# A change to a kernel

A Trainium2 kernel in raw Bass for eight cores. Each change is traced through the code before it is run; then its result is given, and at the end why.

## The inputs

From the reference program:

~~~python
D_MODEL = 4096
BATCH = 1
SEQ = 8192
DEPTH = 1
HEAD_DIM = 128
N_Q_HEADS = D_MODEL // HEAD_DIM
N_KV_HEADS = max(N_Q_HEADS // 4, 1)
GROUP = N_Q_HEADS // N_KV_HEADS
ATTN_WIDTH = N_Q_HEADS * HEAD_DIM
KV_WIDTH = N_KV_HEADS * HEAD_DIM
WINDOW = 128
BLOCK = 128
ROPE_THETA = 500000.0
ROT_DIM = HEAD_DIM // 4
CONV_WIDTH = D_MODEL
CONV_K = 3
RMS_EPS = 1e-6
Q_END = ATTN_WIDTH
K_END = Q_END + KV_WIDTH
V_END = K_END + KV_WIDTH
AG_END = V_END + ATTN_WIDTH
CB_END = AG_END + CONV_WIDTH
CC_END = CB_END + CONV_WIDTH
CX_END = CC_END + CONV_WIDTH
CG_END = CX_END + CONV_WIDTH
MA_END = CG_END + D_MODEL
MB_END = MA_END + D_MODEL
IN_COLS = MB_END
kernel_name = "hybrid_gated_swa_shortconv_encoder"
def setup_inputs(seed: int = 0) -> dict:
    key = jax.random.key(seed)
    ks = jax.random.split(key, 12)
    f32 = jnp.float32
    x = jax.random.normal(ks[0], (BATCH, SEQ, D_MODEL), f32)
    norm_pre = 1.0 + 0.05 * jax.random.normal(ks[1], (DEPTH, D_MODEL), f32)
    w_in = jax.random.normal(ks[2], (DEPTH, D_MODEL, IN_COLS), f32) * D_MODEL ** -0.5
    b_merge = 0.1 * jax.random.normal(ks[3], (DEPTH, 2 * D_MODEL), f32)
    attn_sink = 0.5 * jax.random.normal(ks[4], (DEPTH, N_Q_HEADS), f32)
    conv_w = jax.random.normal(ks[5], (DEPTH, CONV_K, CONV_WIDTH), f32) * CONV_K ** -0.5
    conv_b = 0.05 * jax.random.normal(ks[6], (DEPTH, CONV_WIDTH), f32)
    w_attn_out = jax.random.normal(ks[7], (DEPTH, ATTN_WIDTH, D_MODEL), f32) * ATTN_WIDTH ** -0.5
    w_conv_out = jax.random.normal(ks[8], (DEPTH, CONV_WIDTH, D_MODEL), f32) * CONV_WIDTH ** -0.5
    w_out = jax.random.normal(ks[9], (DEPTH, D_MODEL, D_MODEL), f32) * D_MODEL ** -0.5
    norm_post = 1.0 + 0.05 * jax.random.normal(ks[10], (DEPTH, D_MODEL), f32)
    return {"x": x, "norm_pre": norm_pre, "w_in": w_in, "b_merge": b_merge,
            "attn_sink": attn_sink, "conv_w": conv_w, "conv_b": conv_b,
            "w_attn_out": w_attn_out, "w_conv_out": w_conv_out, "w_out": w_out,
            "norm_post": norm_post}
~~~

## The kernel

This version passes the check below. Parts that the changes do not touch are left out, as marked.

~~~python
import numpy as np
import ml_dtypes
from contextlib import ExitStack
import concourse.bass as bass
import concourse.mybir as mybir
from concourse.bass_utils import run_bass_kernel_spmd
F32 = mybir.dt.float32
BF16 = mybir.dt.bfloat16
AF = mybir.ActivationFunctionType
ALU = mybir.AluOpType
AX = mybir.AxisListType
D = 4096
S = 8192
NCORES = 8
TOK = S // NCORES
EXT = TOK + 256
KC = D // 128
HD = 128
NQH = 32
NKVH = 8
EPS = 1e-6
SCALE = HD ** -0.5
NSLOT = 4
T_Q = 0
T_K = 32
T_V = 40
T_AG = 48
# ... lines 28 to 31 left out
T_MA = 208
T_MB = 240
N_IN = 272
SB_CONST = 16512
SB_RING = SB_CONST + 6144
SB_X = SB_RING + NSLOT * 8192
SB_R = SB_X + KC * EXT * 2
SB_R2 = SB_R + KC * TOK * 2
SB_END = 229344
# ... lines 41 to 49 left out
        self.es = es
        self.esem = {e: Sem(es.enter_context(nc.semaphore("sq_" + e))) for e in COMPUTE}
        self.waited = {e: {} for e in ENGS}
        self.ops = {e: [] for e in ENGS}
    def new_sem(self, name):
        return Sem(self.es.enter_context(self.nc.semaphore(name)))
# ... lines 56 to 66 left out
    def op(self, eng, fn, waits=(), signal=True):
        w = self._waits(eng, waits)
        inc = None
        ticket = None
        if signal:
            s = self.esem[eng]
            s.count += 1
            inc = (s.h, 1)
            ticket = (s, s.count)
        self.ops[eng].append((fn, w, inc))
        return ticket
    def dma(self, eng, out, in_, dsem, waits=()):
        w = self._waits(eng, waits)
        dsem.count += 16
        self.ops[eng].append((lambda e: e.dma_start(out=out, in_=in_), w, (dsem.h, 16)))
        return (dsem, dsem.count)
    def wait_only(self, eng, waits):
        w = self._waits(eng, waits)
        if w:
            self.ops[eng].append((None, w, None))
    def done(self, *engs):
        return [(self.esem[e], self.esem[e].count) for e in engs if self.esem[e].count]
# ... lines 89 to 115 left out
class Ring:
    def __init__(self, cx, slots):
        self.cx = cx
        self.slots = slots
        self.lds = {e: [cx.new_sem("wld_%s%d" % (e, i)) for i in range(len(slots))] for e in ("pool", "sp")}
        self.free = [None] * len(slots)
        self.n = 0
    def load(self, src, eng="pool", waits=()):
        i = self.n % len(self.slots)
        self.n += 1
        t = self.cx.dma(eng, self.slots[i][:], src, self.lds[eng][i], waits=[self.free[i]] + list(waits))
        return i, t
def fl(*ts):
    o = []
    for t in ts:
        if isinstance(t, list):
            o.extend(fl(*t))
        elif t is not None:
            o.append(t)
    return o
def build_nc():
    nc = bass.Bass("TRN2", target_bir_lowering=False)
    din = lambda name, shape, dt=F32: nc.dram_tensor(name, shape, dt, kind="ExternalInput").ap()
    x_ext = din("x_ext", [EXT, D])
    w_in = din("w_in", [N_IN, 128, D])
    w_a = din("w_a", [KC, 128, D])
    w_b = din("w_b", [KC, 128, D])
    w_o = din("w_o", [KC, 128, D])
    bm_d = din("bm", [128, 64])
    sink_d = din("sinkb", [128, NQH])
    convw_d = din("convw", [128, 3 * KC])
    convb_d = din("convb", [128, KC])
# ... lines 148 to 160 stand in the diff
    wo_bf = dscr("wo_bf", [KC, 128, D], BF16)
    with ExitStack() as es:
        cx = Ctx(nc, es)
        at = lambda name, shape, dt, off: nc.alloc_sbuf_tensor_at(name, shape, dt, offset=off)
        cur = [SB_CONST]
        def const(name, shape, dt):
            n = shape[1] * (4 if dt == F32 else 2)
            t = at(name, shape, dt, cur[0])
            cur[0] += (n + 31) // 32 * 32
            assert cur[0] <= SB_RING
# ... lines 171 to 183 stand in the diff
        def region(base):
            pos = [base]
            def take(name, shape, dt):
                n = (4 if dt == F32 else 2)
                for s_ in shape[1:]:
                    n *= s_
                t = at(name, shape, dt, pos[0])
                pos[0] += (n + 31) // 32 * 32
                assert pos[0] <= SB_END, name
                return t
# ... lines 194 to 207 stand in the diff
        mas = [cx.new_sem("mas%d" % i) for i in range(2)]
        wsem = cx.new_sem("wocast")
        osem = [cx.new_sem("ost%d" % i) for i in range(8)]
        xrs = [cx.new_sem("xr%d" % i) for i in range(3)]
        hT = at("hT", [128, KC, EXT], BF16, SB_X)
        OWN2 = [(128, 512), (640, 512)]
# ... lines 214 to 216 left out
        def proj(src, rhs_fn, chunks, inter=None, every=4, kc_waits=None):
            si, lt = ring.load(src)
            wt = ring.slots[si][:].rearrange("p (k c) -> p k c", c=128)
            ticket = None
            for kc in range(KC):
                for ci, (tok0, n, bi) in enumerate(chunks):
                    waits = []
                    if kc == 0:
                        waits = fl(lt, bfree[bi])
                    if kc_waits is not None and ci == 0 and kc in kc_waits:
                        waits = waits + list(kc_waits[kc])
                    lastm = kc == KC - 1 and ci == len(chunks) - 1
                    fn = (lambda e, o=banks[bi][:, 0:n], l=wt[:, kc, :], r=rhs_fn(kc, tok0, n), s=(kc == 0), p=(kc == KC - 1):
                          e.matmul(o, l, r, start=s, stop=p))
                    ticket = cx.op("pe", fn, waits=waits, signal=lastm)
                if inter is not None and kc % every == every - 1 and kc != KC - 1:
                    next(inter, None)
            ring.free[si] = ticket
            return ticket
        P = region(SB_R)
        xt = [P("xt%d" % i, [128, D], F32) for i in range(2)]
        hnb = [P("hnb%d" % i, [128, D], BF16) for i in range(2)]
        junk = P("junk0", [128, D], BF16)
# ... lines 240 to 246 stand in the diff
        hn_free = [None, None]
        bbf = [banks[i][:].bitcast(BF16) for i in range(8)]
        junk_free = None
        for t in range(10):
            b = t % 2
            lt = cx.dma("sp", xt[b][:], x_ext[t * 128:(t + 1) * 128, :], xsem[b], waits=fl(xt_free[b]))
            t_sq = cx.op("act", lambda e, b=b, t=t: e.activation(junk[:], xt[b][:], AF.Square, accum_out=st[:, t:t + 1]),
                         waits=fl(lt, junk_free))
            junk_free = t_sq
            t1 = cx.op("dve", lambda e, t=t: e.tensor_scalar(st[:, 10 + t:11 + t], st[:, t:t + 1], 1.0 / D, EPS,
                                                              ALU.mult, ALU.add), waits=[t_sq])
            t2 = cx.op("act", lambda e, t=t: e.activation(st[:, 20 + t:21 + t], st[:, 10 + t:11 + t], AF.Sqrt),
                       waits=[t1])
            t3 = cx.op("dve", lambda e, t=t: e.reciprocal(st[:, 30 + t:31 + t], st[:, 20 + t:21 + t]), waits=[t2])
            t4 = cx.op("dve", lambda e, b=b, t=t: e.scalar_tensor_tensor(
                hnb[b][:], xt[b][:], st[:, 30 + t:31 + t], gbc[:], ALU.mult, ALU.mult),
                waits=fl(t3, lt, tgb, hn_free[b]))
            xt_free[b] = [t4, t_sq]
            tp = None
            for g in range(4):
                bi = b * 4 + g
                for i in range(8):
                    kc = g * 8 + i
                    tp = cx.op("pe", lambda e, bi=bi, i=i, b=b, kc=kc: e.transpose(
                        bbf[bi][:, i * 128:(i + 1) * 128], hnb[b][:, kc * 128:(kc + 1) * 128], identb[:]),
                        waits=fl(t4, ct, bfree[bi]) if i == 0 else (), signal=(i == 7))
                src = bbf[bi][:, :].rearrange("p (k d) -> p k d", d=128)
                dst = hT[:, g * 8:(g + 1) * 8, t * 128:(t + 1) * 128]
                if g % 2 == 0:
                    ev = cx.op("act", lambda e, src=src, dst=dst: e.activation(dst, src, AF.Copy), waits=[tp])
                else:
                    ev = cx.op("dve", lambda e, src=src, dst=dst: e.tensor_copy(dst, src), waits=[tp])
# ... lines 279 to 534 stand in the diff
        for q in range(8):
            lds.append(cx.dma("sp", agT[:, q * 4:(q + 1) * 4, :], ag_sp[q * 4:(q + 1) * 4].rearrange("j p t -> p j t"),
                              ldq[q], waits=fence))
        rhs_ag = lambda kc, tok0, n: agT[:, kc, tok0:tok0 + n]
        gA_ready = [None, None]
# ... lines 540 to 542 left out
        def emit_LA(j):
            pb = pair()
            tL = proj(w_in[T_MA + j], rhs_h, [(tok0, n, pb[i]) for i, (tok0, n) in enumerate(OWN2)])
            for i in range(2):
                ea = cx.op("act", lambda e, i=i, j=j, pb=pb: e.activation(
                    gA[j % 2][:, i * 512:(i + 1) * 512], banks[pb[i]][:, :], AF.Sigmoid, bias=bm[:, j:j + 1]),
                    waits=fl(tL, gA_free[j % 2]))
                bfree[pb[i]] = [ea]
            gA_ready[j % 2] = ea
        def emit_YA(j):
# ... lines 553 to 555 left out
            for i in range(2):
                vm = cx.op("dve", lambda e, i=i, j=j, pa=pa: e.tensor_tensor(
# ... lines 558 to 571 left out
        P = region(SB_R2)
# ... lines 573 to 578 left out
        fence = cx.done("act", "dve") + ma_spill[-2:]
        cx.wait_only("act", fence)
        cx.wait_only("dve", fence)
        PA = (0, 1, 2)
# ... lines 583 to 588 left out
        for c in range(KC):
# ... lines 590 to 601 left out
            a0 = cx.op("act", lambda e, c=c: e.activation(c0t[:], u[:, 1:1025], AF.Identity, bias=convb[:, c:c + 1],
                                                          scale=convw[:, KC + c:KC + c + 1]), waits=fl(ed, c2_free))
            v1 = cx.op("dve", lambda e, c=c: e.scalar_tensor_tensor(c0t[:], u[:, 0:1024], convw[:, c:c + 1], c0t[:],
                                                                     ALU.mult, ALU.add), waits=fl(a0, ed))
            v2 = cx.op("dve", lambda e, c=c: e.scalar_tensor_tensor(c2t[:], u[:, 2:1026],
                                                                     convw[:, 2 * KC + c:2 * KC + c + 1], c0t[:],
                                                                     ALU.mult, ALU.add), waits=fl(v1, tB_free))
            u_free = v2
            tBk = proj(w_in[T_CB + c], rhs_h, [(tok0, n, PA[i]) for i, (tok0, n) in enumerate(OWN2)])
            for i in range(2):
                vb = cx.op("dve", lambda e, i=i: e.tensor_tensor(tB[:, i * 512:(i + 1) * 512], banks[PA[i]][:, :],
# ... lines 613 to 617 left out
            for i in range(2):
                eg = cx.op("act", lambda e, i=i: e.activation(sgc[:, i * 512:(i + 1) * 512], banks[PB[i]][:, :],
                                                               AF.Silu), waits=fl(tG, tB_free))
                bfree[PB[i]] = [eg]
            tB_free = cx.op("dve", lambda e, c=c: e.tensor_tensor(cbT[:, c, :], tB[:], sgc[:], ALU.mult),
                            waits=fl(eg, vb))
# ... lines 624 to 645 stand in the diff
        tYb = P("tYb", [128, TOK], F32)
        rhs_cb = lambda kc, tok0, n: cbT[:, kc, tok0:tok0 + n]
        gld_free = [cb_done, cb_done]
        mld_free = [h_done, h_done]
        tYb_free = None
        m_done = None
        for j in range(KC):
            jb = j % 2
            pa = pair()
            lg = cx.dma("sp", gld[jb][:], gb_sp[j], gbs[jb], waits=fl(gb_spill[j], gld_free[jb]))
            lm = cx.dma("sp", mld[jb][:], ma_sp[j], mas[jb], waits=fl(ma_spill[j], mld_free[jb]))
            tY = proj(w_b[j], rhs_cb, [(tok0, n, pa[i]) for i, (tok0, n) in enumerate(OWNL)],
                      kc_waits={0: [cb_done]} if j == 0 else None)
            for i in range(2):
                vm = cx.op("dve", lambda e, i=i, jb=jb, pa=pa: e.tensor_tensor(
# ... lines 661 to 670 left out
        P = region(SB_R)
# ... lines 672 to 686 left out
        for half in range(2):
            for c in range(8):
# ... lines 689 to 763 left out
                else:
# ... lines 765 to 767 left out
                    ev = [evac(t) for t in range(4)]
# ... lines 769 to 772 left out
        cx.wait_only("sp", stores)
        cx.wait_only("pool", stores)
        cx.run()
        return nc
def _tiles(w, n):
    r, c = w.shape
    return np.ascontiguousarray(w.reshape(r // 128, 128, c // n, n).transpose(2, 1, 0, 3)).reshape(c // n, 128, r // 128 * n)
# ... lines 780 to 786 stand in the diff
    bm = np.ascontiguousarray(np.asarray(b_merge, f32).reshape(64, 128).T)
    sinkb = np.ascontiguousarray(np.broadcast_to(np.asarray(attn_sink, f32).reshape(1, NQH), (128, NQH)))
    cw = np.asarray(conv_w, f32).reshape(3, KC, 128)
    convw = np.ascontiguousarray(cw.transpose(2, 0, 1).reshape(128, 3 * KC))
    convb = np.ascontiguousarray(np.asarray(conv_b, f32).reshape(KC, 128).T)
# ... lines 792 to 808 stand in the diff
    xpad[128:128 + S] = x2
    in_maps = []
    for c in range(NCORES):
        pos = (np.arange(EXT, dtype=np.int64) + c * TOK - 128)
        posf = np.clip(pos, 0, S - 1).astype(f32)
# ... lines 814 to 829 stand in the diff
    in_maps = _host_prep(x, norm_pre, w_in, b_merge, attn_sink, conv_w, conv_b, w_attn_out, w_conv_out, w_out,
                         norm_post)
    nc = build_nc()
    res = run_bass_kernel_spmd(nc, in_maps, core_ids=list(range(NCORES)))
    outs = [np.asarray(r["out"], dtype=np.float32) for r in res.results]
    return np.concatenate(outs, axis=0).reshape(1, S, D)
~~~

## The check

Each version is built for the chip and then run in the instruction-level simulator with its race detector on. The run must end, and the outputs must be finite and agree with the reference within bounds. A version can fail by a data race, a semaphore race, a deadlock, NaN or inf, wrong values, a read of memory that it has not written, or a refusal by the build. The simulator fills memory that was never written with NaN and refuses most reads of bytes that still belong to an earlier tile. The race detector takes semaphore waits and drains, with what follows from them, as order. Queue order serves between TensorE's matmuls and transposes, except in the row-tile case below; on another engine it does not order a compute instruction's write after an earlier compute instruction's read, whatever the distance. It also counts as data races, when nothing orders them, two engines on one PSUM bank and 32-partition quadrant, reads included; two matmuls from different row tiles of one tiling mode into one bank and quadrant; and two Pool instructions in which different Q7 cores both read or both write the same 16 partitions, the cores being counted from each operand's start partition. A wait on an engine's compute instruction covers its earlier compute instructions. Most reads of SBUF or PSUM bytes last written under another tensor's name are refused, padding included.

## Change 1, to the kernel above

~~~diff
--- before.py
+++ after.py
@@ -148,13 +148,12 @@
     gpost_d = din("gpost", [128, D])
     gprebc_d = din("gprebc", [128, D])
     identb_d = din("identb", [128, 128], BF16)
-    onesb_d = din("onesb", [128, 128], BF16)
-    masks_d = din("masks", [128, 4 * 128], BF16)
-    rm_d = din("rmat", [128, 128])
-    cos_d = din("cosT", [32, EXT])
-    sin_d = din("sinT", [32, EXT])
+    masks_d = din("masks", [128, 3 * 512], BF16)
+    cos_d = din("cosT", [48, EXT])
+    sin_d = din("sinT", [48, EXT])
     out_d = nc.dram_tensor("out", [TOK, D], F32, kind="ExternalOutput").ap()
     dscr = lambda name, shape, dt: nc.dram_tensor(name, shape, dt, kind="Internal").ap()
+    sg_sp = dscr("sg_sp", [KC, 128, TOK], F32)
     ag_sp = dscr("ag_sp", [KC, 128, TOK], BF16)
     ma_sp = dscr("ma_sp", [KC, 128, TOK], F32)
     gb_sp = dscr("gb_sp", [KC, 128, TOK], F32)
@@ -171,13 +170,11 @@
             return t
         bm = const("bm_s", [128, 64], F32)
         sinkb = const("sink_s", [128, NQH], F32)
-        esink = const("esink_s", [128, NQH], F32)
         convw = const("convw_s", [128, 3 * KC], F32)
         convb = const("convb_s", [128, KC], F32)
         identb = const("identb_s", [128, 128], BF16)
-        onesb = const("onesb_s", [128, 128], BF16)
-        masks = const("masks_s", [128, 512], BF16)
-        rmat = const("rmat_s", [128, 128], F32)
+        sinks = const("sinks_s", [128, NQH], F32)
+        masks = const("masks_s", [128, 3 * 512], BF16)
         ssq = const("ssq_s", [128, 64], F32)
         rso = const("rso_s", [128, 32], F32)
         st = const("st_s", [128, 40], F32)
@@ -194,14 +191,16 @@
             return take
         slots = [at("wr%d" % i, [128, D], BF16, SB_RING + i * 8192) for i in range(NSLOT)]
         ring = Ring(cx, slots)
-        banks = [es.enter_context(nc.psum_tensor("bank%d" % i, [128, 512], F32)) for i in range(8)]
+        ps = es.enter_context(nc.psum_tensor("ps", [128, 4096], F32))
+        banks = [ps[:, i * 512:(i + 1) * 512] for i in range(8)]
         bfree = [[] for _ in range(8)]
         csem = cx.new_sem("const")
         xsem = [cx.new_sem("xld%d" % i) for i in range(2)]
         gsem = cx.new_sem("gprel")
         gsem2 = cx.new_sem("gpostl")
         tsem = cx.new_sem("tabs")
-        ksem = cx.new_sem("kswap")
+        sgs = [cx.new_sem("sgs%d" % i) for i in range(2)]
+        ags = [cx.new_sem("ags%d" % i) for i in range(2)]
         ldq = [cx.new_sem("ldq%d" % i) for i in range(8)]
         spl = [cx.new_sem("spl%d" % i) for i in range(2)]
         gbs = [cx.new_sem("gbs%d" % i) for i in range(2)]
@@ -240,7 +239,7 @@
         gbc = P("gbc", [128, D], F32)
         ct = None
         for (s_t, d_t) in [(bm, bm_d), (sinkb, sink_d), (convw, convw_d), (convb, convb_d), (identb, identb_d),
-                           (onesb, onesb_d), (masks, masks_d), (rmat, rm_d)]:
+                           (masks, masks_d)]:
             ct = cx.dma("sp", s_t[:], d_t, csem)
         tgb = cx.dma("sp", gbc[:], gprebc_d, gsem)
         xt_free = [None, None]
@@ -279,256 +278,273 @@
                 bfree[bi] = [ev]
             hn_free[b] = tp
         cx.wait_only("pe", fl(bfree))
-        P = region(SB_R)
-        kT = P("kT", [128, NKVH, EXT], BF16)
-        vtok = P("vtok", [128, 10, 1024], BF16)
-        cosT = P("cosT_s", [32, EXT], F32)
-        sinS = P("sinS_s", [32, EXT], F32)
-        att_base = SB_R + 2 * 20480 + 2 * EXT * 4
-        P = region(att_base)
-        k32 = P("k32", [32, EXT], F32)
-        ksw = P("ksw", [32, EXT], F32)
-        kt1 = P("kt1", [32, EXT], F32)
-        kt2 = P("kt2", [32, EXT], F32)
-        vT_sb = [P("vTsb%d" % i, [128, EXT], BF16) for i in range(2)]
-        fence = cx.done("pe", "act", "dve")
-        tc1 = cx.dma("sp", cosT[:], cos_d, tsem, waits=fence)
-        tc2 = cx.dma("sp", sinS[:], sin_d, tsem, waits=fence)
-        cx.wait_only("act", cx.done("dve"))
-        cx.wait_only("dve", cx.done("act"))
-        sets = [(0, 1, 2), (3, 4, 5)]
-        CH3 = [(0, 512), (512, 512), (1024, 256)]
-        pending = None
-        k_post = None
-        vsb_free = [None, None]
-        for ti in range(16):
-            isk = ti < 8
-            g = ti % 8
-            bs = sets[ti % 2]
-            tk = proj(w_in[(T_K if isk else T_V) + g], rhs_h, [(tok0, n, bs[i]) for i, (tok0, n) in enumerate(CH3)])
-            if pending is not None:
-                pending()
-                pending = None
-            if isk:
-                for i, (tok0, n) in enumerate(CH3):
-                    ea = cx.op("act", lambda e, g=g, i=i, tok0=tok0, n=n, bs=bs: e.activation(
-                        kT[:, g, tok0:tok0 + n], banks[bs[i]][:, 0:n], AF.Copy), waits=[tk])
-                    ed = cx.op("act", lambda e, i=i, tok0=tok0, n=n, bs=bs: e.activation(
-                        k32[0:32, tok0:tok0 + n], banks[bs[i]][0:32, 0:n], AF.Copy), waits=fl(tk, k_post))
-                    bfree[bs[i]] = [ed]
-                d1 = cx.dma("sp", ksw[0:16, :], k32[16:32, :], ksem, waits=fl(ed, k_post))
-                d2 = cx.dma("sp", ksw[16:32, :], k32[0:16, :], ksem, waits=fl(ed, k_post))
-                o1 = cx.op("dve", lambda e: e.tensor_tensor(kt1[:], k32[:], cosT[:], ALU.mult),
-                           waits=fl(ed, tc1, tc2, k_post))
-                o2 = cx.op("dve", lambda e: e.tensor_tensor(kt2[:], ksw[:], sinS[:], ALU.mult),
-                           waits=fl(d1, d2, tc2, k_post))
-                k_post = cx.op("dve", lambda e, g=g: e.tensor_tensor(kT[0:32, g, :], kt1[:], kt2[:], ALU.add),
-                               waits=[o1, o2, ea])
-            else:
-                vb = ti % 2
-                for i, (tok0, n) in enumerate(CH3):
-                    ea = cx.op("act", lambda e, vb=vb, i=i, tok0=tok0, n=n, bs=bs: e.activation(
-                        vT_sb[vb][:, tok0:tok0 + n], banks[bs[i]][:, 0:n], AF.Copy), waits=fl(tk, vsb_free[vb]))
-                    bfree[bs[i]] = [ea]
-                def post(g=g, vb=vb, ea=ea):
-                    for t in range(10):
-                        bi = 6 + t // 5
-                        tpt = cx.op("pe", lambda e, bi=bi, t=t, vb=vb: e.transpose(
-                            bbf[bi][:, (t % 5) * 128:(t % 5 + 1) * 128], vT_sb[vb][:, t * 128:(t + 1) * 128], identb[:]),
-                            waits=fl(ea, bfree[bi]) if t % 5 == 0 else (), signal=(t % 5 == 4))
-                        if t % 5 == 4:
-                            c1 = cx.op("dve", lambda e, g=g, bi=bi, t=t: e.tensor_copy(
-                                vtok[:, t - 4:t + 1, g * 128:(g + 1) * 128],
-                                bbf[bi][:, 0:640].rearrange("p (t d) -> p t d", d=128)), waits=[tpt])
-                            bfree[bi] = [c1]
-                    vsb_free[vb] = tpt
-                pending = post
-        pending()
-        P = region(att_base)
-        qT = [P("qT%d" % i, [128, TOK], BF16) for i in range(2)]
-        q32 = P("q32", [128, TOK], F32)
-        qsw = P("qsw", [32, TOK], F32)
-        sg = [P("sg%d" % i, [128, TOK], F32) for i in range(2)]
-        pT = [P("pT%d" % i, [128, 384], BF16) for i in range(3)]
-        sgt = P("sgt", [128, TOK], F32)
-        rden = P("rden", [128, 512], F32)
-        agf = P("agf", [128, 512], F32)
-        agout = [P("agout%d" % i, [128, TOK], BF16) for i in range(2)]
-        cx.wait_only("act", cx.done("dve", "pe"))
-        cx.wait_only("dve", cx.done("act", "pe"))
-        t_es = cx.op("act", lambda e: e.activation(esink[:], sinkb[:], AF.Exp), waits=[ct])
-        A = (0, 1)
-        B = (2, 3)
-        A_free = fl(bfree[0], bfree[1])
-        B_free = fl(bfree[2], bfree[3])
-        q_ready = [None, None]
-        q_free = [None, None]
-        sg_ready = [None, None]
-        sg_free = [None, None]
-        sgt_free = None
-        rot_free = None
-        s_free = [fl(bfree[4]), fl(bfree[5])]
-        pT_free = [None, None, None]
-        acc_free = fl(bfree[6], bfree[7])
-        ag_free = [None, None]
-        cnt = {"s": 0, "p": 0}
-        ag_spill = []
-        rden_free = None
-        agf_free = None
-        def attention(h):
-            nonlocal acc_free, rden_free, agf_free
-            g = h // 4
-            hb = h % 2
-            last_s = None
-            for hf in range(2):
-                tiles = list(range(4 * hf, 4 * hf + 6))
-                info = {}
-                def emit_S(t):
-                    nonlocal last_s
-                    n_lo = max(t - 2, 4 * hf)
-                    n_hi = min(t, 4 * hf + 3)
-                    N = (n_hi - n_lo + 1) * 128
-                    si = cnt["s"] % 2
-                    cnt["s"] += 1
-                    pi = cnt["p"] % 3
-                    cnt["p"] += 1
-                    sb_ = banks[4 + si]
-                    mlist = []
-                    for n in range(n_lo, n_hi + 1):
-                        mi = None
-                        if n == t:
-                            mi = 0 if t == 0 else 1
-                        elif n == t - 2:
-                            mi = 3 if t == 9 else 2
-                        if mi is not None:
-                            mlist.append(((n - n_lo) * 128, mi))
-                    ts = cx.op("pe", lambda e, sb_=sb_, t=t, n_lo=n_lo, N=N: e.matmul(
-                        sb_[:, 0:N], kT[:, g, t * 128:(t + 1) * 128], qT[hb][:, n_lo * 128:n_lo * 128 + N],
-                        start=True, stop=True), waits=fl(q_ready[hb], s_free[si]), signal=(len(mlist) == 0))
-                    for k_, (off, mi) in enumerate(mlist):
-                        lastm = (k_ == len(mlist) - 1)
-                        ts = cx.op("pe", lambda e, sb_=sb_, off=off, mi=mi: e.matmul(
-                            sb_[:, off:off + 128], identb[:], masks[:, mi * 128:(mi + 1) * 128],
-                            start=False, stop=True, skip_group_check=True), signal=lastm)
-                    last_s = ts
-                    te = cx.op("act", lambda e, sb_=sb_, pi=pi, N=N: e.activation(
-                        pT[pi][:, 0:N], sb_[:, 0:N], AF.Exp, scale=SCALE), waits=fl(ts, pT_free[pi], t_es))
-                    s_free[si] = [te]
-                    info[t] = (pi, n_lo, N, te)
-                def emit_PV(t):
-                    pi, n_lo, N, te = info[t]
-                    c0 = (n_lo - 4 * hf) * 128
-                    first = (t == tiles[0])
-                    cx.op("pe", lambda e, t=t, pi=pi, c0=c0, N=N, first=first: e.matmul(
-                        banks[6][:, c0:c0 + N], vtok[:, t, g * 128:(g + 1) * 128], pT[pi][:, 0:N],
-                        start=first, stop=True, skip_group_check=True),
-                        waits=fl(te, acc_free if first else None), signal=False)
-                    td = cx.op("pe", lambda e, pi=pi, c0=c0, N=N, first=first: e.matmul(
-                        banks[7][:, c0:c0 + N], onesb[:], pT[pi][:, 0:N],
-                        start=first, stop=True, skip_group_check=True), signal=True)
-                    pT_free[pi] = td
-                    return td
-                emit_S(tiles[0])
-                yield
-                td = None
-                for i, t in enumerate(tiles):
-                    if i + 1 < len(tiles):
-                        emit_S(tiles[i + 1])
-                    td = emit_PV(t)
-                    yield
-                e1 = cx.op("act", lambda e, h=h: e.activation(rden[:], banks[7][:], AF.Ln, bias=esink[:, h:h + 1]),
-                           waits=fl(td, t_es, rden_free))
-                e2 = cx.op("act", lambda e: e.activation(rden[:], rden[:], AF.Exp, scale=-1.0), waits=[e1])
-                e3 = cx.op("dve", lambda e: e.tensor_tensor(agf[:], banks[6][:], rden[:], ALU.mult),
-                           waits=fl(e2, td, agf_free))
-                e4 = cx.op("dve", lambda e, hf=hf, hb=hb: e.tensor_tensor(
-                    agout[hb][:, hf * 512:(hf + 1) * 512], agf[:], sg[hb][:, hf * 512:(hf + 1) * 512],
-                    ALU.mult), waits=fl(e3, sg_ready[hb], ag_free[hb]))
-                acc_free = [e3, e1]
-                rden_free = e3
-                agf_free = e4
-            q_free[hb] = last_s
-            sg_free[hb] = e4
-            dsp = cx.dma("sp", ag_sp[h], agout[hb][:], spl[hb], waits=[e4])
-            ag_free[hb] = dsp
-            ag_spill.append(dsp)
-        for h in range(NQH + 1):
-            gen = attention(h - 1) if h >= 1 else None
-            if h < NQH:
-                hb = h % 2
-                bfree[0] = bfree[1] = fl(A_free)
-                tq = proj(w_in[T_Q + h], rhs_h, [(tok0, n, A[i]) for i, (tok0, n) in enumerate(OWN2)], inter=gen)
-                for i in range(2):
-                    ea = cx.op("act", lambda e, hb=hb, i=i: e.activation(
-                        qT[hb][:, i * 512:(i + 1) * 512], banks[A[i]][:, :], AF.Copy), waits=fl(tq, q_free[hb]))
-                    ed = cx.op("act", lambda e, i=i: e.activation(
-                        q32[:, i * 512:(i + 1) * 512], banks[A[i]][:, :], AF.Copy), waits=fl(tq, rot_free))
-                def rot_hook(hb=hb, ea=ea, ed=ed):
-                    nonlocal A_free, rot_free
-                    for i in range(2):
-                        tr = cx.op("pe", lambda e, i=i: e.matmul(
-                            banks[A[i]][:, :], rmat[:], q32[:, i * 512:(i + 1) * 512], start=True, stop=True),
-                            waits=fl(ea, ed, ct), signal=(i == 1))
-                    for i in range(2):
-                        ev = cx.op("act", lambda e, i=i: e.activation(
-                            qsw[:, i * 512:(i + 1) * 512], banks[A[i]][0:32, :], AF.Copy), waits=fl(tr, rot_free))
-                    o1 = cx.op("dve", lambda e: e.tensor_tensor(q32[0:32, :], q32[0:32, :], cosT[:, 128:128 + TOK],
-                                                                ALU.mult), waits=fl(tr, ed, rot_free))
-                    o2 = cx.op("dve", lambda e: e.tensor_tensor(qsw[:], qsw[:], sinS[:, 128:128 + TOK], ALU.mult),
-                               waits=fl(ev, rot_free))
-                    o3 = cx.op("dve", lambda e, hb=hb: e.tensor_tensor(qT[hb][0:32, :], q32[0:32, :], qsw[:], ALU.add),
-                               waits=fl(o1, o2, ea, q_free[hb]))
-                    rot_free = o3
-                    A_free = [ea, ed, ev]
-                    q_ready[hb] = [o3, ea]
-                A_free = [ea, ed]
-                q_ready[hb] = None
-                def g_inter(gen=gen, hook=rot_hook):
-                    step = 0
-                    fin = gen is None
-                    while True:
-                        if step == 1:
-                            hook()
-                        if not fin:
-                            try:
-                                next(gen)
-                            except StopIteration:
-                                fin = True
-                        step += 1
-                        yield
-                bfree[2] = bfree[3] = fl(B_free)
-                tg = proj(w_in[T_AG + h], rhs_h, [(tok0, n, B[i]) for i, (tok0, n) in enumerate(OWN2)],
-                          inter=g_inter())
-                for i in range(2):
-                    a1 = cx.op("act", lambda e, i=i: e.activation(
-                        sgt[:, i * 512:(i + 1) * 512], banks[B[i]][:, :], AF.Exp, scale=-1.0), waits=fl(tg, sgt_free))
-                    a2 = cx.op("act", lambda e, i=i: e.activation(
-                        sgt[:, i * 512:(i + 1) * 512], sgt[:, i * 512:(i + 1) * 512], AF.Ln, bias=1.0), waits=[a1])
-                    ea = cx.op("act", lambda e, i=i: e.activation(
-                        sgt[:, i * 512:(i + 1) * 512], sgt[:, i * 512:(i + 1) * 512], AF.Exp, scale=-1.0), waits=[a2])
-                    eb = cx.op("dve", lambda e, hb=hb, i=i: e.tensor_tensor(
-                        sg[hb][:, i * 512:(i + 1) * 512], banks[B[i]][:, :], sgt[:, i * 512:(i + 1) * 512],
-                        ALU.mult), waits=fl(ea, sg_free[hb]))
-                sgt_free = eb
-                B_free = [ea, eb]
-                sg_ready[hb] = eb
-            if gen is not None:
-                for _ in gen:
-                    pass
-        bfree[0] = bfree[1] = fl(A_free)
-        bfree[2] = bfree[3] = fl(B_free)
-        bfree[4], bfree[5] = s_free
-        bfree[6] = bfree[7] = fl(acc_free)
         np_ = [0]
         def pair():
             p = PAIRS[np_[0] % 4]
             np_[0] += 1
             return p
+        sgst = [at("sgst%d" % i, [128, TOK], F32, SB_END - 8224 + i * 4096) for i in range(2)]
+        sgst_free = [None, None]
+        sg_spill = []
+        for h in range(NQH):
+            pb = pair()
+            tg = proj(w_in[T_AG + h], rhs_h, [(tok0, n, pb[i]) for i, (tok0, n) in enumerate(OWN2)])
+            for i in range(2):
+                ea = cx.op("act", lambda e, h=h, i=i, pb=pb: e.activation(
+                    sgst[h % 2][:, i * 512:(i + 1) * 512], banks[pb[i]][:, :], AF.Silu), waits=fl(tg, sgst_free[h % 2]))
+                bfree[pb[i]] = [ea]
+            sgst_free[h % 2] = cx.dma("sp", sg_sp[h], sgst[h % 2][:], spl[h % 2], waits=[ea])
+            sg_spill.append(sgst_free[h % 2])
+        P = region(SB_R)
+        cosT = P("cosT_s", [48, EXT], F32)
+        sinT = P("sinT_s", [48, EXT], F32)
+        kT = [P("kT%d" % i, [128, EXT], BF16) for i in range(2)]
+        vtok = [P("vtok%d" % i, [128, 10, 128], BF16) for i in range(2)]
+        qT = [P("qT%d" % i, [128, 4, TOK], BF16) for i in range(2)]
+        rt = P("rt", [48, TOK], F32)
+        rsw = P("rsw", [48, TOK], F32)
+        pr = [P("pr%d" % i, [128, 385], F32) for i in range(4)]
+        pb16 = [P("pb%d" % i, [128, 384], BF16) for i in range(6)]
+        pT = [P("pT%d" % i, [128, 768], BF16) for i in range(2)]
+        sgl = [P("sgl%d" % i, [128, 4, 512], F32) for i in range(2)]
+        ago = [P("ago%d" % i, [128, 4, 512], BF16) for i in range(2)]
+        nm = P("nm", [128, 8], F32)
+        den = P("den", [128, 8], F32)
+        rden = P("rden", [128, 8], F32)
+        fence = cx.done("pe", "act", "dve") + sg_spill[-2:]
+        tc1 = cx.dma("sp", cosT[:], cos_d, tsem, waits=fence)
+        tc2 = cx.dma("sp", sinT[:], sin_d, tsem, waits=fence)
+        cx.wait_only("act", fence)
+        cx.wait_only("dve", fence)
+        t_sk = cx.op("dve", lambda e: e.tensor_scalar(sinks[:], sinkb[:], 1.0 / SCALE, None, ALU.mult), waits=[ct])
+        s2 = ps[:, 4 * 512:6 * 512].rearrange("p (b n) -> p b n", n=512)
+        sS = [None, None]
+        t_rz = cx.op("dve", lambda e: e.memset(rsw[0:32, :], 0.0))
+        k_free = [None, None]
+        v_free = [None, None]
+        q_free = [None, None]
+        k_ready = [None, None]
+        v_ready = [None, None]
+        q_ready = [None, None]
+        rot_free = t_rz
+        pr_free = [None] * 4
+        pb_free = [None] * 6
+        pT_free = [None, None]
+        sgl_free = [None, None]
+        sgl_ready = [None, None]
+        ago_free = [None, None]
+        ag_spill = []
+        def rotary(psrc, n, off, tab, dst, waits):
+            nonlocal rot_free
+            v = rt[:, off:off + n]
+            w1 = rsw[:, off:off + n]
+            cs, sn = tab(cosT), tab(sinT)
+            sh = (lambda a: a.rearrange("p (a b) -> p a b", b=128)) if len(psrc.shape) == 3 else (lambda a: a)
+            o1 = cx.op("dve", lambda e: e.tensor_tensor(sh(w1)[0:16], psrc[32:48], sn[32:48], ALU.mult),
+                       waits=fl(waits, rot_free, tc1, tc2))
+            o2 = cx.op("dve", lambda e: e.tensor_tensor(sh(w1)[32:48], psrc[0:16], sn[0:16], ALU.mult),
+                       waits=fl(waits, rot_free))
+            o3 = cx.op("dve", lambda e: e.tensor_tensor(sh(v), psrc[0:48], cs[0:48], ALU.mult),
+                       waits=fl(waits, rot_free))
+            o4 = cx.op("dve", lambda e: e.tensor_tensor(dst, sh(v), sh(w1), ALU.add), waits=[o1, o2, o3])
+            rot_free = o4
+            return o3, o4
+        ext_mid = lambda t: t[:, 128:128 + TOK]
+        halo = lambda t: t.rearrange("p (a b) -> p a b", b=128)[:, 0::9, :]
+        def unit_S(u):
+            g, n, hp = u // 16, (u % 16) // 2, u % 2
+            gb = g % 2
+            if u % 16 == 0:
+                sS[0] = cx.op("dve", lambda e, g=g: e.tensor_copy(
+                    s2[:, :, 385:386], sinks[:, 4 * g:4 * g + 2].rearrange("p (a b) -> p a b", b=1)),
+                    waits=fl(bfree[4], bfree[5], t_sk))
+                sS[1] = cx.op("dve", lambda e, g=g: e.tensor_copy(
+                    s2[:, :, 0:1], sinks[:, 4 * g + 2:4 * g + 4].rearrange("p (a b) -> p a b", b=1)),
+                    waits=fl(bfree[4], bfree[5], t_sk))
+            if n % 4 == 0 and hp == 0:
+                th = n // 4
+                sgl_ready[th] = cx.dma("sp", sgl[th][:], sg_sp[4 * g:4 * g + 4, :, th * 512:(th + 1) * 512]
+                                       .rearrange("h p t -> p h t"), sgs[th], waits=fl(sgl_free[th], sg_spill[-2:], t_rz))
+            for i in range(2):
+                hl = hp * 2 + i
+                ts = cx.op("pe", lambda e, i=i, hl=hl, n=n, gb=gb: e.matmul(
+                    banks[4 + i][:, 1:385], qT[gb][:, hl, n * 128:(n + 1) * 128], kT[gb][:, n * 128:n * 128 + 384],
+                    start=True, stop=True), waits=fl(k_ready[gb], q_ready[gb], bfree[4 + i], sS))
+            if u % 16 == 15:
+                k_free[gb] = ts
+                q_free[gb] = ts
+            mi = 0 if n == 0 else (2 if n == 7 else 1)
+            uc = (u % 4) * 2
+            lo = 1 - hp
+            edges = s2[:, :, 1:385].rearrange("p b (k n) -> p b k n", n=128)[:, :, 0::2, :]
+            m1 = cx.op("dve", lambda e, mi=mi: e.tensor_tensor(
+                edges, edges, masks[:, mi * 512:(mi + 1) * 512].rearrange("p (b k n) -> p b k n", b=2, k=2), ALU.add),
+                waits=[ts])
+            m2 = cx.op("dve", lambda e, lo=lo, uc=uc: e.reduce_max(nm[:, uc:uc + 2], s2[:, :, lo:lo + 385], AX.X, negate=True),
+                       waits=[m1])
+            m3 = cx.op("dve", lambda e, uc=uc: e.tensor_scalar(nm[:, uc:uc + 2], nm[:, uc:uc + 2], SCALE, None, ALU.mult),
+                       waits=[m2])
+            te = []
+            for i in range(2):
+                hl = hp * 2 + i
+                te.append(cx.op("act", lambda e, i=i, hl=hl, uc=uc, lo=lo: e.activation(
+                    pr[hl][:], banks[4 + i][:, lo:lo + 385], AF.Exp, bias=nm[:, uc + i:uc + i + 1], scale=SCALE,
+                    accum_out=den[:, uc + i:uc + i + 1]), waits=fl(m3, pr_free[hl])))
+                bfree[4 + i] = [te[i]]
+            rd = cx.op("dve", lambda e, uc=uc: e.reciprocal(rden[:, uc:uc + 2], den[:, uc:uc + 2]), waits=fl(te))
+            for i in range(2):
+                hl = hp * 2 + i
+                bi = (u % 3) * 2 + i
+                sc = cx.op("act", lambda e, i=i, hl=hl, bi=bi, uc=uc, hp=hp: e.activation(
+                    pb16[bi][:], pr[hl][:, hp:hp + 384], AF.Copy, scale=rden[:, uc + i:uc + i + 1]),
+                    waits=fl(rd, te[i], pb_free[bi]))
+                pr_free[hl] = sc
+            p_ready[u] = sc
+        def unit_T(u):
+            for k in range(3):
+                for i in range(2):
+                    bi = (u % 3) * 2 + i
+                    tt = cx.op("pe", lambda e, k=k, i=i, bi=bi: e.transpose(
+                        bbf[6][:, k * 256 + i * 128:k * 256 + (i + 1) * 128], pb16[bi][:, k * 128:(k + 1) * 128],
+                        identb[:]), waits=fl(p_ready[u], bfree[6]) if k + i == 0 else (), signal=(k == 2 and i == 1))
+            pb_free[(u % 3) * 2] = pb_free[(u % 3) * 2 + 1] = tt
+            ev = cx.op("act", lambda e, b=u % 2: e.activation(pT[b][:], bbf[6][:, 0:768], AF.Copy),
+                       waits=fl(tt, pT_free[u % 2]))
+            bfree[6] = [ev]
+            pT_ready[u] = ev
+        def unit_V(u):
+            g, n, hp = u // 16, (u % 16) // 2, u % 2
+            gb = g % 2
+            c0 = hp * 256
+            for k in range(3):
+                tv = cx.op("pe", lambda e, k=k, n=n, gb=gb, c0=c0, b=u % 2: e.matmul(
+                    banks[7][:, c0:c0 + 256], vtok[gb][:, n + k, :], pT[b][:, k * 256:(k + 1) * 256],
+                    start=(k == 0), stop=(k == 2)),
+                    waits=fl(v_ready[gb], pT_ready[u], bfree[7]) if k == 0 else (), signal=(k == 2))
+            pT_free[u % 2] = tv
+            if u % 16 == 15:
+                v_free[gb] = tv
+            th, nn = n // 4, n % 4
+            av = cx.op("dve", lambda e, hp=hp, th=th, nn=nn, c0=c0: e.tensor_tensor(
+                ago[th][:, hp * 2:hp * 2 + 2, nn * 128:(nn + 1) * 128],
+                banks[7][:, c0:c0 + 256].rearrange("p (a b) -> p a b", b=128),
+                sgl[th][:, hp * 2:hp * 2 + 2, nn * 128:(nn + 1) * 128], ALU.mult),
+                waits=fl(tv, sgl_ready[th], ago_free[th]))
+            bfree[7] = [av]
+            if nn == 3 and hp == 1:
+                sgl_free[th] = av
+                ago_free[th] = cx.dma("sp", ag_sp[4 * g:4 * g + 4, :, th * 512:(th + 1) * 512].rearrange("h p t -> p h t"),
+                                      ago[th][:], ags[th], waits=[av])
+                ag_spill.append(ago_free[th])
+        p_ready = {}
+        pT_ready = {}
+        def attention():
+            for s in range(18 * NKVH + 8):
+                for fn, back in ((unit_S, 0), (unit_T, 2), (unit_V, 3)):
+                    g, r = divmod(s - back, 18)
+                    if s >= back and r < 16 and g < NKVH:
+                        fn(g * 16 + r)
+                yield
+        gen = None
+        def slot():
+            if gen is not None:
+                next(gen, None)
+        def hooked(src, chunks, bks):
+            si, lt = ring.load(src)
+            wt = ring.slots[si][:].rearrange("p (k c) -> p k c", c=128)
+            for kc in range(KC):
+                for ci, ((tok0, n), bi) in enumerate(zip(chunks, bks)):
+                    fn = (lambda e, o=banks[bi][:, 0:n], l=wt[:, kc, :], r=rhs_h(kc, tok0, n), s=(kc == 0), p=(kc == KC - 1):
+                          e.matmul(o, l, r, start=s, stop=p))
+                    t = cx.op("pe", fn, waits=fl(lt, bfree[bi]) if kc == 0 else (),
+                              signal=(kc == KC - 1 and ci == len(chunks) - 1))
+                if kc % 8 == 7 and kc != KC - 1:
+                    slot()
+            ring.free[si] = t
+            return t, wt, si
+        def keys(g):
+            gb = g % 2
+            t, wt, si = hooked(w_in[T_K + g], OWN2, (0, 1))
+            hx = hT[:].rearrange("p k (a b) -> p k a b", b=128)
+            for kc in range(KC):
+                th = cx.op("pe", lambda e, kc=kc: e.matmul(
+                    banks[3][:, 0:256].rearrange("p (a b) -> p a b", b=128), wt[:, kc, :], hx[:, kc, 0::9, :],
+                    start=(kc == 0), stop=(kc == KC - 1)), waits=fl(bfree[3]) if kc == 0 else (), signal=(kc == KC - 1))
+            ring.free[si] = th
+            for i in range(2):
+                ea = cx.op("act", lambda e, gb=gb, i=i: e.activation(
+                    kT[gb][:, 128 + i * 512:128 + (i + 1) * 512], banks[i][:], AF.Copy), waits=fl(t, k_free[gb]))
+            for i in range(2):
+                o3, o4 = rotary(banks[i][:], 512, i * 512, lambda tb, i=i: tb[:, 128 + i * 512:128 + (i + 1) * 512],
+                                kT[gb][0:48, 128 + i * 512:128 + (i + 1) * 512], fl(t, ea, k_free[gb]))
+                bfree[i] = [o3, ea]
+            p3 = banks[3][:, 0:256].rearrange("p (a b) -> p a b", b=128)
+            ea = cx.op("act", lambda e, gb=gb: e.activation(halo(kT[gb][:]), p3, AF.Copy), waits=fl(th, k_free[gb]))
+            o3, o4 = rotary(p3, 256, 0, lambda tb: halo(tb[:]), halo(kT[gb][:])[0:48], fl(th, ea, k_free[gb]))
+            bfree[3] = [o3, ea]
+            k_ready[gb] = [o4, ea]
+        def values(g):
+            gb = g % 2
+            si, lt = ring.load(w_in[T_V + g])
+            wt = ring.slots[si][:].rearrange("p (k c) -> p k c", c=128)
+            for t in range(10):
+                bi = (2, 3, 2)[t // 4]
+                col = (t % 4) * 128
+                for kc in range(KC):
+                    tv = cx.op("pe", lambda e, bi=bi, col=col, kc=kc, t=t: e.matmul(
+                        banks[bi][:, col:col + 128], hT[:, kc, t * 128:(t + 1) * 128], wt[:, kc, :],
+                        start=(kc == 0), stop=(kc == KC - 1)),
+                        waits=fl(lt, bfree[bi]) if kc == 0 and t % 4 == 0 else (), signal=(kc == KC - 1))
+                if t % 4 == 3 or t == 9:
+                    n = t % 4 + 1
+                    ev = cx.op("act", lambda e, gb=gb, bi=bi, t=t, n=n: e.activation(
+                        vtok[gb][:, t - n + 1:t + 1, :], banks[bi][:, 0:n * 128].rearrange("p (a b) -> p a b", b=128),
+                        AF.Copy), waits=fl(tv, v_free[gb]))
+                    bfree[bi] = [ev]
+                if t in (2, 5, 8):
+                    slot()
+            ring.free[si] = tv
+            v_ready[gb] = [ev]
+        def queries(g):
+            gb = g % 2
+            for hl in range(4):
+                bks = ((0, 1), (2, 3))[hl % 2]
+                t, _, _ = hooked(w_in[T_Q + 4 * g + hl], OWN2, bks)
+                for i in range(2):
+                    ea = cx.op("act", lambda e, gb=gb, hl=hl, i=i, b=bks[i]: e.activation(
+                        qT[gb][:, hl, i * 512:(i + 1) * 512], banks[b][:], AF.Copy), waits=fl(t, q_free[gb]))
+                for i in range(2):
+                    o3, o4 = rotary(banks[bks[i]][:], 512, i * 512, lambda tb, i=i: tb[:, 128 + i * 512:128 + (i + 1) * 512],
+                                    qT[gb][0:48, hl, i * 512:(i + 1) * 512], fl(t, ea, q_free[gb]))
+                    bfree[bks[i]] = [o3, ea]
+            q_ready[gb] = [o4, ea]
+        gst = [at("gst%d" % i, [128, TOK], F32, SB_END - 8224 + i * 4096) for i in range(2)]
+        gst_free = fl(sg_spill[-1])
+        gst_free = [gst_free, gst_free]
+        gb_spill = []
+        def emit_LB(j, bks, task):
+            tL = task(j, bks)
+            for i in range(2):
+                ea = cx.op("act", lambda e, i=i, j=j, b=bks[i]: e.activation(
+                    gst[j % 2][:, i * 512:(i + 1) * 512], banks[b][:, :], AF.Sigmoid, bias=bm[:, 32 + j:33 + j]),
+                    waits=fl(tL, gst_free[j % 2]))
+                bfree[bks[i]] = [ea]
+            gst_free[j % 2] = cx.dma("sp", gb_sp[j], gst[j % 2][:], spl[j % 2], waits=[ea])
+            gb_spill.append(gst_free[j % 2])
+        for g in range(NKVH):
+            keys(g)
+            values(g)
+            queries(g)
+            if g == 0:
+                gen = attention()
+        NFILL = 10
+        for j in range(NFILL):
+            emit_LB(j, ((0, 1), (2, 3))[j % 2], lambda j, bks: hooked(w_in[T_MB + j], OWN2, bks)[0])
         P = region(SB_R)
         agT = P("agT", [128, KC, TOK], BF16)
         gA = [P("gA%d" % i, [128, TOK], F32) for i in range(2)]
         mst = [P("mst%d" % i, [128, TOK], F32) for i in range(2)]
-        fence = cx.done("pe", "act", "dve") + ag_spill[-2:]
+        fence = cx.done("pe", "act", "dve") + ag_spill[-2:] + gb_spill[-2:]
         cx.wait_only("act", fence)
         cx.wait_only("dve", fence)
         lds = []
@@ -624,22 +640,16 @@
             wo_cast = cx.dma("pool", wo_bf[c], w_o[c], wsem)
         cb_done = tB_free
         P = region(SB_R2)
-        gst = [P("gst%d" % i, [128, TOK], F32) for i in range(2)]
+        gst = [P("gst%db" % i, [128, TOK], F32) for i in range(2)]
         gld = [P("gld%d" % i, [128, TOK], F32) for i in range(2)]
         cx.wait_only("act", cx.done("dve"))
-        gst_free = [None, None]
-        gb_spill = []
-        for j in range(KC):
-            pb = pair()
-            tL = proj(w_in[T_MB + j], rhs_h, [(tok0, n, pb[i]) for i, (tok0, n) in enumerate(OWN2)])
-            for i in range(2):
-                ea = cx.op("act", lambda e, i=i, j=j, pb=pb: e.activation(
-                    gst[j % 2][:, i * 512:(i + 1) * 512], banks[pb[i]][:, :], AF.Sigmoid, bias=bm[:, 32 + j:33 + j]),
-                    waits=fl(tL, gst_free[j % 2]))
-                bfree[pb[i]] = [ea]
-            gst_free[j % 2] = cx.dma("sp", gb_sp[j], gst[j % 2][:], spl[j % 2], waits=[ea])
-            gb_spill.append(gst_free[j % 2])
-        h_done = tL
+        def task_LB(j, bks):
+            nonlocal h_done
+            h_done = proj(w_in[T_MB + j], rhs_h, [(tok0, n, bks[i]) for i, (tok0, n) in enumerate(OWN2)])
+            return h_done
+        h_done = None
+        for j in range(NFILL, KC):
+            emit_LB(j, pair(), task_LB)
         P = region(SB_X)
         mT = [P("mT%d" % i, [128, KC, 512], BF16) for i in range(2)]
         mld = [P("mld%d" % i, [128, TOK], F32) for i in range(2)]
@@ -780,7 +790,10 @@
 def _host_prep(x, norm_pre, w_in, b_merge, attn_sink, conv_w, conv_b, w_attn_out, w_conv_out, w_out, norm_post):
     f32 = np.float32
     x2 = np.asarray(x, f32).reshape(S, D)
-    w_in2 = _tiles(np.asarray(w_in, f32).reshape(D, -1), 128)
+    cols = np.arange(N_IN * 128)
+    hd = cols[:T_V * 128].reshape(-1, 128)
+    cols[:T_V * 128] = hd[:, np.concatenate([np.arange(16), np.arange(32, 48), np.arange(16, 32), np.arange(48, 128)])].ravel()
+    w_in2 = _tiles(np.asarray(w_in, f32).reshape(D, -1)[:, cols], 128)
     w_a2 = _tiles(np.asarray(w_attn_out, f32).reshape(D, D), 128)
     w_b2 = _tiles(np.asarray(w_conv_out, f32).reshape(D, D), 128)
     w_o2 = np.ascontiguousarray(np.asarray(w_out, f32).reshape(4, 8, 128, 8, 512).transpose(3, 0, 2, 1, 4)).reshape(KC, 128, D)
@@ -792,17 +805,10 @@
     gpost = np.ascontiguousarray(np.broadcast_to(np.asarray(norm_post, f32).reshape(1, D), (128, D)))
     gprebc = np.ascontiguousarray(np.broadcast_to(np.asarray(norm_pre, f32).reshape(1, D), (128, D)))
     identb = np.eye(128, dtype=f32).astype(ml_dtypes.bfloat16)
-    onesb = np.ones((128, 128), dtype=f32).astype(ml_dtypes.bfloat16)
-    jj = np.arange(128)[:, None]
-    ii = np.arange(128)[None, :]
-    NEG = np.float32(-30000.0)
-    mL = np.where(jj >= ii, np.float32(0.0), NEG).astype(f32)
-    mR = np.where(jj <= ii, np.float32(0.0), NEG).astype(f32)
-    full = np.full((128, 128), NEG, f32)
-    rmat = np.zeros((128, 128), f32)
-    for p in range(16):
-        rmat[p + 16, p] = 1.0
-        rmat[p, p + 16] = 1.0
+    qi = np.arange(128)[:, None]
+    kj = np.arange(384)[None, :]
+    band = (kj >= qi) & (kj <= qi + 256)
+    NEG = np.float32(-1e30)
     rot = 32
     inv_freq = (np.float32(500000.0) ** (-np.arange(0, rot, 2, dtype=f32) / np.float32(rot))).astype(f32)
     xpad = np.zeros((S + 256, D), f32)
@@ -814,16 +820,20 @@
         ang = (posf[:, None] * inv_freq[None, :]).astype(f32)
         cosv = np.cos(ang).astype(f32).T
         sinv = np.sin(ang).astype(f32).T
-        cosT = np.ascontiguousarray(np.concatenate([cosv, cosv], axis=0))
-        sinS = np.ascontiguousarray(np.concatenate([-sinv, sinv], axis=0))
-        masks = np.concatenate([full if c == 0 else mL, mL, mR, full if c == NCORES - 1 else mR], axis=1)
+        one = np.ones_like(cosv)
+        cosT = np.ascontiguousarray(np.concatenate([cosv, one, cosv], axis=0))
+        sinT = np.ascontiguousarray(np.concatenate([sinv, 0 * one, -sinv], axis=0))
+        lo = band & ((kj >= 128) | (c > 0))
+        hi = band & ((kj < 256) | (c < NCORES - 1))
+        edge = [np.where(m, np.float32(0.0), NEG).reshape(128, 1, 3, 128)[:, :, 0::2] for m in (lo, band, hi)]
+        masks = np.concatenate([np.broadcast_to(m, (128, 2, 2, 128)).reshape(128, 512) for m in edge], axis=1)
         in_maps.append({
             "x_ext": np.ascontiguousarray(xpad[c * TOK:c * TOK + EXT]),
             "w_in": w_in2, "w_a": w_a2, "w_b": w_b2, "w_o": w_o2,
             "bm": bm, "sinkb": sinkb, "convw": convw, "convb": convb, "gpost": gpost, "gprebc": gprebc,
-            "identb": identb, "onesb": onesb,
+            "identb": identb,
             "masks": np.ascontiguousarray(masks).astype(ml_dtypes.bfloat16),
-            "cosT": cosT, "sinT": sinS, "rmat": rmat,
+            "cosT": cosT, "sinT": sinT,
         })
     return in_maps
 def kernel(x, norm_pre, w_in, b_merge, attn_sink, conv_w, conv_b, w_attn_out, w_conv_out, w_out, norm_post):
~~~

### Trace

**Step 1. Hunks in order.**
- DRAM inputs: `onesb`, `rmat` dropped, masks become [128,1536], tables 48 rows; new `sg_sp`.
- Constants: `sinks` added, `masks_s` 3072 B, three removed.
- PSUM: one tensor `ps`, `banks` become its slices. Semaphores `sgs`, `ags` replace `ksem`.
- Phase 0: the const load list is shorter.
- Attention rewritten: a silu(gate) spill through `sgst`, then per-group keys/values/queries with `attention()` interleaved, then 10 `emit_LB` tasks through a first `gst`.
- The agT fence adds `gb_spill[-2:]`.
- Merge gate: `gst` is bound again at `SB_R2`, and `emit_LB` runs for j=10..31.
- Host: Q/K columns permuted; new masks and tables.

**Step 2. Space.** The bases are `SB_RING` 22656, `SB_X` 55424, `SB_R` 137344, `SB_R2` 202880. Constants: 256+128+384+128+256+128+3072+256+128+160 = 4896, under 6144. Attention region: tables end at 147584, kT 152704, vtok 157824, qT 174208, rt/rsw 182400, pr (4×1568) 188672, pb 193280, pT 196352, sgl 212736, ago 220928, and nm/den/rden 221024. `sgst` and the first `gst` start at 229344−8224 = 221120. Everything fits. Phase 0 ends at 211072, below `sgst`.

**Step 3. Does the rotary read unwritten bytes or mix partitions wrongly?** New partitions 0-15 hold the first half and 32-47 the second. `o1` gives x2·(−sin) into `rsw[0:16]`, and `o2` gives x1·sin into `rsw[32:48]`. Rows 16-31 come from `e.memset(rsw[0:32, :], 0.0)`, and cosine is one there. `o1` has one PSUM and one SBUF input, both at 32. `o4` reads two SBUF inputs, both at partition 0, so the VectorE cross-quadrant hang in the Trainium skill's VectorE page does not apply. `o4` waits `[o1, o2, o3]`, and the next call's three waits on `rot_free` protect rt and rsw. V columns begin at `T_V*128` and stay unpermuted.

**Step 4. PSUM score banks.** Scores fill columns 1..384. Sinks sit at 385 (hp=0) and 0 (hp=1). `sS` is written at u%16==0 after `bfree[4]` and `bfree[5]`, and PE waits `sS`. For hp=0, lo=1 reads 1..385; for hp=1, lo=0 reads 0..384. `m1` waits ts, `m2` waits m1, ACT waits m3, and the next matmul waits `bfree[4 + i]`. VectorE and ScalarE therefore never meet on a bank. `m1` has one PSUM input stream beside the SBUF masks.

**Step 5. Group buffers.** `gen` starts after g=0. Each later group gives 3+3+12 = 18 slots, so group a's S units are emitted during g=a+1, and g=1..7 cover s=0..125. `kT[gb]` is rewritten by keys(a+2) after `k_free` was set at s=18a+15. The last V unit of a is at s=18a+18, the first slot of keys(a+2), before values(a+2) replaces `v_ready`. These orders are closed by `k_free` and `v_free`.

**Step 6. Small slots.** `nm`, `den` and `rden` rotate over four units. `rd` waits both `te`, which come after the ACT reads of four units earlier. `pb16` rotates over three with `pb_free`, and pT over two with `pT_free`.

**Step 7. Which `gst` does each instruction in `emit_LB` name?** `cx.op` stores the function: `self.ops[eng].append((fn, w, inc))`. It is not called there; `cx.run()` comes at the end of `build_nc`. The ACT lambda is `lambda e, i=i, j=j, b=bks[i]: e.activation(gst[j % 2][:, ...`. It binds i, j and b as defaults but not `gst`, a local of `build_nc` seen through the closure. The spill `cx.dma("sp", gb_sp[j], gst[j % 2][:], ...)` evaluates its argument at once. Then `gst = [P("gst%db" % i, ...)]` rebinds the name before `cx.run()`.

So for j=0..9 ACT writes `gst0b`/`gst1b`, while the DMA reads `gst0`/`gst1`. For j=10..31 both name the new pair. The body of `run` is left out, but a stored `fn` taking `e` can only be called after being stored, and the engine blocks follow the whole build.

**Step 8. What do the misdirected writes hit?** `gst0b` is 202880..206976 and `gst1b` is 206976..211072. `sgl0` is 196352..204544 and `sgl1` 204544..212736. For j=0, i=0 the write covers 202880..204928, the last 1664 bytes of `sgl0` among them.

Is `sgl0` live then? Task j=0 runs slots s=126,127,128. At s=126, `unit_S(112)` has n=0, hp=0 and issues the DMA into `sgl[0]` for group 7. Its completion, `sgl_ready[0]`, is waited only by `av` in `unit_V`, first at s=129, which belongs to task j=1.

**Step 9. Could another wait order that DMA before the ACT write?** The ACT write waits `tL` (PE) and `gst_free[0]`, an old `spl` count. Up to s=128, DVE's only V unit in these slots is r=15 of group 6, which waits the older `sgl_ready[1]`. PE takes no `sgs` wait. No path leads from the new `sgs[0]` increment to ACT. The ACT write and the DMA write into `sgl0` are unordered, a data race whatever their actual timing. For `sgl1`, the group 6 read precedes `m3` of s=127, which ACT waited, so that part is ordered.

**Step 10. Later consequences.** After i=1, the spill for j=0 reads bytes of `gst0` that were last written as `sgst0`, also refusable. At s=130, V for head 3 reads tokens 0..127 of `sgl0`, of which 96..127 were overwritten. Both follow the first conflicting ACT write.

**Step 11. The rest.** The agT fence contains `gb_spill[-2:]`. The host mask broadcast (128,1,2,128) to (128,2,2,128) matches `masks[:, mi * 512:...]`. `h_done` is bound in `build_nc`, so the `nonlocal` is valid.

**Step 12. Weighing.** The late-bound `gst` is certain. Its first effect in time should be ACT writing `gst0b` over `sgl0` with nothing ordering it against the sgl load. The foreign-name read by the spill comes just after and is the close rival. The forecast is a data race.

Verdict before the run: it fails with a data race (chance of passing: 3 in 100).

### Result

The version failed with a data race.

~~~text
RaceCondition: Single-core race (core 0)
WRITE(gst0b_109) without proper synchronization with prior op WRITE(sgl0_88) that updates sgs0 to 128, but this WRITE only waited on sgs0 >= 112. The prior op is SDMA packets on HWDGE queue of SP (qSPDynamicHW) engines 0,1,2,3,4,5,6,7,8,9,10,11,12,13,14,15 (#78 on engine 0).
Prior Instruction I-37999 :  SP DMACopy out=[dt.float32@sgl0_88_set:[[2048, 128], [512, 4], [1, 512]]] in=[dt.float32@sg_sp_set+3670016:[[1024, 128], [131072, 4], [1, 512]]] queue=qSPDynamicHW mode=Copy oob_is_err=True cce_op=AluOpType.bypass single_packet=False ant_dge_precooked=True  update:S[sgs0]+=16
Current Instruction I-32926 : ACT Activation out=[dt.float32@gst0b_109_set:[[1024, 128], [1, 512]]] in=[dt.float32@ps_set:[[4096, 128], [1, 512]], dt.float32@bm_s_43_set+32:[[64, 128], [1, 1]], 1, 0] func=ActivationFunctionType.Sigmoid  update:S[sq_act]++1
~~~

## Trying a fix

Steps 7 to 9 found this: late-bound `gst` sends the ACT Sigmoid write into `gst0b_109`, over `sgl0_88`. The group 7 load raises `sgs0` to 128, while that write is ordered only after 112. `emit_LB` must bind the buffer when the instruction is stored.

~~~diff
--- before.py
+++ after.py
@@ -526,6 +526,6 @@
             tL = task(j, bks)
             for i in range(2):
-                ea = cx.op("act", lambda e, i=i, j=j, b=bks[i]: e.activation(
-                    gst[j % 2][:, i * 512:(i + 1) * 512], banks[b][:, :], AF.Sigmoid, bias=bm[:, 32 + j:33 + j]),
+                ea = cx.op("act", lambda e, i=i, j=j, b=bks[i], d=gst[j % 2]: e.activation(
+                    d[:, i * 512:(i + 1) * 512], banks[b][:, :], AF.Sigmoid, bias=bm[:, 32 + j:33 + j]),
                     waits=fl(tL, gst_free[j % 2]))
                 bfree[bks[i]] = [ea]
~~~

With `d` bound at storing time, tasks 0 to 9 write the pair at 221120, above `rden`, and their spills read that same pair; tasks 10 to 31 use the new pair on both sides. No count or address changes. The ten fill tasks give 30 slots, enough for s=126 to 151. The remaining risk is a fault hidden in the later phases, such as another name rebound in left-out lines or wrong values from attention. Chance of passing: 88 in 100.

The patched version passed the check.

The run confirms that binding `d=gst[j % 2]` when the instruction is stored cures the fault, and no second fault showed behind it. It confirms nothing about a chip, where the patched version was not run. The patch adds no wait and gives up no overlap and no part of the change. The printed lines show no other buffer name that is left unbound in a stored lambda and bound again.

## Why change 1 failed

The rule is Python's: a free name in a lambda is looked up when the lambda is called, and `op` only stores it. Before the change `gst` was bound once, so the late lookup found the same pair as the spill's argument.

The checker asks for a semaphore path between these two overlapping writes. A chip would be harmed too: ACT could overwrite gates still to be used, while the spill sends bytes the sigmoid never wrote.

The trace in hindsight. The forecast was right, and for the real cause. Step 7 decided it by asking when `gst` is looked up, and steps 8 and 9 then named the exact pair.

Step 7 partly rested on the left-out body of `run`. The result settles that doubt, since an instruction of group 7's time is printed with the later buffer's name. It also settles the order guessed in step 12: the race is met before the spill's read of foreign-name bytes in step 10. The patched version has neither that read nor the overwritten gates, as ACT there writes `gst0` and `gst1` in tasks 0 to 9.

To carry over. When deferred lambdas build the instructions and a change rebinds a buffer name later in the same function, check that each lambda stored before the rebinding fixes its buffer when it is stored, for instance by a default argument. Compare it with DMA calls beside it that evaluate the name at once, then lay the rebound address over what is live at that time.
